# A change to a kernel

A Trainium2 kernel in raw Bass. Each change is traced through the code before it is run; then its result is given, and at the end why.

## The inputs

From the reference program:

~~~python
D_MODEL = 1024
BATCH = 1
SEQ = 512
DEPTH = 2
CHUNK = 128
A_HEADS = 4
A_HEAD_DIM = D_MODEL // 8
A_WIDTH = A_HEADS * A_HEAD_DIM
POOL_WINDOWS = (2, 4, 8, 16)
POOL_GROUPS = len(POOL_WINDOWS)
POOL_DIM = D_MODEL // 8
B_WIDTH = POOL_GROUPS * POOL_DIM
MIX_WIDTH = A_WIDTH + B_WIDTH
IN_WIDTH = 2 * A_WIDTH + B_WIDTH
CONV_DIM = D_MODEL
CONV_WIDTH = 31
FFN_DIM = ((8 * D_MODEL // 3 + 127) // 128) * 128
FFN_CONV_WIDTH = 3
DEEPNORM_ALPHA = (2 * DEPTH) ** 0.25
DEEPNORM_BETA = (8 * DEPTH) ** -0.25
ADA_INIT = 0.5
LN_EPS = 1e-5
N_EVEN = (DEPTH + 1) // 2
N_ODD = DEPTH // 2
_first_inputs = first_inputs
_narrow_inputs = first_inputs
GRID_W = 64
CTX_LEN = 256
HEAD_DIM = 64
MIX_WIDTH_2 = D_MODEL
A_HEADS_2 = MIX_WIDTH_2 // (2 * HEAD_DIM)
A_WIDTH_2 = A_HEADS_2 * HEAD_DIM
DECAY_LORA = 64
ICLR_LORA = 64
GATE_LORA = 128
B_HEADS = MIX_WIDTH_2 // (2 * HEAD_DIM)
B_KV_HEADS = 2
WINDOW = 128
BLOCK = 128
C_HEADS = MIX_WIDTH_2 // (2 * HEAD_DIM)
NA_KH = 8
def setup_inputs(seed=0):
    out = dict(first_inputs(seed))
    for name, value in second_inputs(seed + 1).items():
        if name != "x":
            out[name + "_2"] = value
    return out
def setup_inputs(seed=0):
    import zlib
    import numpy as np
    out = dict(_drawn_inputs(seed))
    spreads = {}
    factors = {'g_post_mix_2': 2.832,
     'g_post_ff_2': 2.887,
     'a_w2_2': 8.0,
     'a_a0_2': 5.018,
     'a_gn_w_2': 4.969,
     'a_gn_b_2': 8.0,
     'b_sink_2': 8.0,
     'c_rpb_2': 5.148,
     'd_q_gain_2': 8.0,
     'd_k_gain_2': 8.0}
    for name, (base, spread) in spreads.items():
        noise = np.random.default_rng([zlib.crc32(name.encode()), seed]).standard_normal(out[name].shape)
        drawn = base * np.exp(spread * noise) if base else spread * noise
        out[name] = __import__('jax').numpy.asarray(drawn.astype(out[name].dtype))
    for name, factor in factors.items():
        out[name] = (out[name] * factor).astype(out[name].dtype)
    return out
~~~

## The kernel

This version passes the check below. Parts that the changes do not touch are left out, as marked.

~~~python
from contextlib import contextmanager
import numpy as np
import concourse.bass as bass
from concourse import mybir
ALU = mybir.AluOpType
ACT = mybir.ActivationFunctionType
AX_X = mybir.AxisListType.X
F32 = mybir.dt.float32
F32R = mybir.dt.float32r
U8 = mybir.dt.uint8
P = 128
D = 1024
# ... lines 13 to 18 left out
BANK = 512
NBANK = 8
# ... lines 21 to 43 left out
PIECE = 1024
PIECES = 2
SIDE_BANK = 7
NROT = 7
# ... lines 48 to 83 left out
class WeightStream:
    def __init__(self, nc, drams, vectors):
# ... lines 86 to 90 left out
        self.hi_buf = nc.alloc_sbuf_tensor("weight_hi", [P, PIECES, PIECE], F32R)
# ... lines 92 to 103 left out
        for name, plan in MAIN:
            at = 0
            waiting = []
            for b, (_, nk, _, width) in enumerate(plan):
# ... lines 108 to 120 left out
                for n, (matrix, side) in enumerate(following):
                    nv = vectors[matrix].shape[2]
# ... lines 123 to 143 left out
        self.first_piece, self.slot, self.before = {}, [], []
# ... lines 145 to 169 left out
    def raw_piece(self, p):
        i, kind, at = self.pieces[p]
        _, n, width = self.blocks[i]
# ... lines 173 to 175 left out
        n = raw.shape[1] * width
        at = self.slot[p]
        flat = [x[:, 0:n] for x in self.third_buf] if at == PIECES else [x[:, at, 0:n] for x in (self.hi_buf, self.lo_buf)]
# ... lines 179 to 184 left out
        i, raw, (hi, _) = self.raw_piece(p)
# ... lines 186 to 211 left out
        i, raw, (hi, _) = self.raw_piece(p)
# ... lines 213 to 268 left out
def build(nc, dram, out_dram, debug=None):
    psum = nc.alloc_psum_tensor("banks", [P, NBANK * BANK], F32)
    ps = [psum[:, i * BANK:(i + 1) * BANK] for i in range(NBANK)]
# ... lines 272 to 276 left out
    def sb(name, shape, dt=F32):
        return nc.alloc_sbuf_tensor(unique(name), shape, dt)
# ... lines 279 to 301 left out
    weights = WeightStream(nc, dram, {name: silu_c1 if plan is ADA1 else silu_c2 for name, plan in ADAS.items()})
# ... lines 303 to 323 left out
    def side_sums(dve, *hosts):
# ... lines 325 to 327 left out
        dve.wait_ge(weights.side_used, max(sides_until[h] for h in hosts))
        for name, first, count in [x for h in hosts for x in SIDES[h]]:
            mod = mods[name]
            nv = mod.shape[2]
# ... lines 332 to 342 left out
    for name, plan in ADAS.items():
        side_base[name] = base
        base += 2 * len(plan) * mods[name].shape[2]
    sides_until, total = {}, 0
    for host, _ in MAIN:
        if host in SIDES:
            total += sum(count for _, _, count in SIDES[host])
            sides_until[host] = total
    def feature_products(pe, host, hT, segments, evacuated, g0=0, after_piece=None, lent=0, given_back=None):
        g = g0
        piece = 0
        for b, (_, _, _, width) in enumerate(dict(MAIN)[host]):
            for _ in range(width // P):
                hi, lo = weights.take(pe)
                for seg in segments(piece) if callable(segments) else segments:
                    if NROT <= g < NROT + lent:
                        pe.wait_ge(given_back, g - NROT + 1)
                    elif g >= NROT:
                        pe.wait_ge(evacuated, g - NROT + 1 - lent)
                    for k in range(DK):
                        last = three_products(ps[g % NROT][:, 0:seg.stop - seg.start], hi[:, k, :], lo[:, k, :],
                                              hT[0][:, k, seg], hT[1][:, k, seg], k == 0, k == DK - 1)
                    g += 1
                last.then_inc(weights.piece_used, 1)
                side_products(pe)
                if after_piece is not None:
                    after_piece(piece)
                piece += 1
        return g
    def token_products(pe, host, tiles, x, mm_done, evacuated, g0=0, by_tile=0):
        plan = dict(MAIN)[host]
        k_tiles = max(k + nk for k, nk, _, _ in plan)
        T = len(tiles)
        p = 0
        total = sum(nk // 2 for _, nk, _, _ in plan)
        for b, (k0, nk, c0, _) in enumerate(plan):
            n = c0 // BANK
            for at in range(0, nk, 2):
                if p >= total - by_tile:
                    continue
                hi, lo = weights.take(pe)
                done = k0 + at + 2 == k_tiles
                for i in range(T):
                    g = g0 + n * T + i
                    if k0 + at == 0 and g >= NROT:
                        pe.wait_ge(evacuated, g - NROT + 1)
                    for kk in range(2):
                        k = k0 + at + kk
                        xh, xl = x(p, kk, i)
                        out = ps[g % NROT][:, :]
                        one = nc.tensor.matmul(out, xh, hi[:, kk, :], start=(k == 0), stop=False)
                        weights.used_by(one)
                        nc.tensor.matmul(out, xl, hi[:, kk, :], start=False, stop=False)
                        last = nc.tensor.matmul(out, xh, lo[:, kk, :], start=False, stop=(k == k_tiles - 1))
                    if done:
                        last.then_inc(mm_done, 1)
                if done:
                    weights.owed = True
                else:
                    last.then_inc(weights.piece_used, 1)
                side_products(pe)
                p += 1
        if by_tile:
            held = [weights.take(pe) for _ in range(by_tile)]
            for e in range(by_tile):
                side_products(pe, weights.at["pe"] - by_tile + e)
            for i in range(T):
                g = g0 + n * T + i
                for e, (hi, lo) in enumerate(held):
                    for kk in range(2):
                        k = k_tiles - 2 * (by_tile - e) + kk
                        xh, xl = x(p + e, kk, i)
                        last = three_token_products(ps[g % NROT][:, :], xh, xl, hi[:, kk, :], lo[:, kk, :], k_tiles, k)
                    if e == by_tile - 1:
                        last.then_inc(mm_done, 1)
                    elif i == T - 1:
                        last.then_inc(weights.piece_used, 1)
            weights.owed = True
        else:
            weights.settle(pe)
        return g0 + (n + 1) * T
    def three_token_products(out, x_hi, x_lo, w_hi, w_lo, k_tiles, k):
# ... lines 425 to 430 stand in the diff
            self.plan = [(k0 + at) for k0, nk, _, _ in dict(MAIN)[host] for at in range(0, nk, 2)]
            slots = PIECES + (host in THIRD_SLOT)
            self.hi = sb("left_hi", [P, slots, 2, n_tok], F32R)
            self.lo = sb("left_lo", [P, slots, 2, n_tok], F32R)
            self.first = weights.first_piece[host]
        def share(self, p):
            k = self.plan[p]
            slot = weights.slot[self.first + p]
            return self.source(k), self.hi[:, slot], self.lo[:, slot]
        def __call__(self, p, kk, i):
            slot = weights.slot[self.first + p]
            cols = slice(i * P, (i + 1) * P)
            return self.hi[:, slot, kk, cols], self.lo[:, slot, kk, cols]
    def setup_stage():
        with stage():
            plan = ADAS[FIRST_ADA]
            blocks = sb("first_blocks", [P, len(plan), BLK])
            loaded, made, silu_done = sem("loaded"), sem("memset"), sem("silu_done")
            block_landed = [sem(f"block_landed{i}") for i in range(len(plan))]
            biased = sem("one_added_to_bias")
            mm_done, x_loaded, ones_made, summed = sem("mm_done"), sem("x_loaded"), sem("ones_made"), sem("block_summed")
            small = [(silu_c1[:, :, 0], dram["c1"]), (silu_c2[:], dram["c2"]), (ident[:], dram["identity"]), (head_ones[:], dram["head_ones"])]
            small += [(ada_bias[name], dram["bias_" + name]) for name in ADAS]
            small += [(gains[name][:], dram["gains_" + name]) for name in gains]
            with nc.Block() as block:
                @block.sync
                def _(sp):
                    for dst, src in small:
                        sp.dma_start(dst, src).then_inc(loaded, 16)
                    n = DK * 256
                    for i in range(len(plan)):
                        sp.dma_start(blocks[:, i, :], dram[FIRST_ADA][i * P * n:(i + 1) * P * n].rearrange("(p n) -> p n", p=P)).then_inc(block_landed[i], 16)
                    sp.dma_start(resid[:, CTX_T:TOK_T, :], dram["x"].rearrange("(t p) d -> p t d", p=P)).then_inc(x_loaded, 16)
                    sp.dma_start(resid[:, 0:CTX_T, :], dram["ctx"].rearrange("(t p) d -> p t d", p=P)).then_inc(x_loaded, 16)
                    weights.load(sp)
                    sp.wait_ge(loaded, len(small) * 16)
                    sp.wait_ge(x_loaded, 32)
                @block.scalar
                def _(act):
                    act.wait_ge(loaded, len(small) * 16)
                    nc.scalar.activation(silu_c1[:, :, 0], silu_c1[:, :, 0], ACT.Silu).then_inc(silu_done, 1)
                    nc.scalar.activation(silu_c2[:], silu_c2[:], ACT.Silu).then_inc(silu_done, 1)
                @block.tensor
                def _(pe):
                    pe.wait_ge(ones_made, 1)
                    for i in range(len(plan)):
                        pe.wait_ge(summed, DK * (i + 1))
                        for j in range(2):
                            for h in range(2):
                                last = nc.tensor.matmul(ps[SIDE_BANK][:, 2 * i + j:2 * i + j + 1], blocks[:, i, h * 256 + j * P:h * 256 + (j + 1) * P],
                                                        ones[:, 0:1], start=(h == 0), stop=(h == 1))
                    last.then_inc(mm_done, 1)
                @block.vector
                def _(dve):
                    nc.vector.memset(ones[:], 1.0).then_inc(ones_made, 1)
                    dve.wait_ge(loaded, len(small) * 16)
                    for name, bias in ada_bias.items():
                        for cols in ([slice(DK, 3 * DK)] if ADAS[name] is ADA1 else [slice(DK, 2 * DK), slice(4 * DK, 5 * DK)]):
                            nc.vector.tensor_scalar(bias[:, cols], bias[:, cols], 1.0, None, ALU.add).then_inc(biased, 1)
                    dve.wait_ge(biased, 8)
                    dve.wait_ge(silu_done, 2)
                    for i in range(len(plan)):
                        dve.wait_ge(block_landed[i], 16)
                        w = blocks[:, i, :].rearrange("p (k n) -> p k n", n=256)
                        for k in range(DK):
                            if k < 2:
                                ins = nc.vector.tensor_scalar(w[:, k, :], w[:, k, :], silu_c1[:, k, :], None, ALU.mult)
                            else:
                                dve.wait_ge(summed, DK * i + k - 1)
                                ins = nc.vector.scalar_tensor_tensor(out=w[:, k % 2, :], in0=w[:, k, :], scalar=silu_c1[:, k, :], in1=w[:, k % 2, :],
                                                                     op0=ALU.mult, op1=ALU.add)
                            ins.then_inc(summed, 1)
                    dve.wait_ge(mm_done, 1)
                    n = 2 * len(plan)
                    nc.vector.tensor_tensor(mods[FIRST_ADA][:, :, 0], ps[SIDE_BANK][:, 0:n], ada_bias[FIRST_ADA], ALU.add)
    def gate_rows_by_dma(pool, sources, spilled, landed):
        for r, cols in sources:
            pool.dma_start(gate_spill[r].rearrange("(f p) -> p f", p=P), cols, allow_slow_non_contiguous=True).then_inc(spilled, 16)
        pool.wait_ge(spilled, 16 * len(sources))
        for r, _ in sources:
            pool.dma_start(gate_rows[:, r, :], gate_spill[r].partition_broadcast(P)).then_inc(landed, 16)
    def to_features_stage(src, tiles, scale, shift, hT, t_base=0, rms=None, beside=None):
        segs = [(0, [t for t in tiles if t >= CTX_T]), (1, [t for t in tiles if t < CTX_T])]
        segs = [(v, ts) for v, ts in segs if ts]
        groups = [(f, v, ts) for f in range(DK) for v, ts in segs]
        by_scalar = [f % 2 == 1 for f, _, _ in groups]
        def so_far(g, scalar):
            return sum(x == scalar for x in by_scalar[:g + 1])
        with stage():
            mm_done, evac, evac_act, chained = sem("mm_done"), sem("evacuated"), sem("evacuated_by_scalar"), sem("vector_step")
            squared, normed, hi_made, lo_made = sem("squared"), sem("normed"), sem("hi_made"), sem("lo_made")
            act_chained, normed_act = sem("scalar_step"), sem("normed_by_scalar")
            if rms:
                scratch, hn, exact = rms
                stats = sb("sum_of_squares", [P, TOK_T])
                root = sb("root", [P, TOK_T])
            else:
                exact = sb("exact", [P, 4, BANK])
            x = hn if rms else src
            def place(g):
                f, v, ts = groups[g]
                cols = slice((ts[0] - t_base) * P, (ts[-1] + 1 - t_base) * P)
                return exact[:, g % 4, 0:len(ts) * P], hT[0][:, f, cols], hT[1][:, f, cols]
            with nc.Block() as block:
                if beside is not None:
                    block.sync(beside)
                @block.scalar
                def _(act):
                    if rms:
                        step = Chain(act, act_chained)
                        for t in tiles:
                            step(nc.scalar.activation(scratch[:], src[:, t, :], ACT.Square, accum_out=stats[:, t:t + 1]))
                        act.sem_inc(squared, 1)
                        act.wait_ge(squared, 2)
                        nc.scalar.activation(root[:, tiles[0]:tiles[-1] + 1], stats[:, tiles[0]:tiles[-1] + 1], ACT.Sqrt).then_inc(squared, 1)
                        act.wait_ge(chained, 1)
                        for t in tiles[1::2]:
                            nc.scalar.mul(hn[:, t, :], src[:, t, :], root[:, t:t + 1]).then_inc(normed_act, 1)
                    for g in range(len(groups) + 1):
                        if g < len(groups) and by_scalar[g]:
                            f, v, ts = groups[g]
                            act.wait_ge(mm_done, g + 1)
                            if g >= 4:
                                act.wait_ge(lo_made, g - 3)
                            nc.scalar.activation(place(g)[0], ps[g % NBANK][:, 0:len(ts) * P], ACT.Identity,
                                                 bias=shift(f, v), scale=scale(f, v)).then_inc(evac_act, 1)
                        if g >= 1:
                            x32, hi, _ = place(g - 1)
                            act.wait_ge(evac_act if by_scalar[g - 1] else evac, so_far(g - 1, by_scalar[g - 1]))
                            nc.scalar.copy(hi, x32).then_inc(hi_made, 1)
                @block.vector
                def _(dve):
                    step = Chain(dve, chained)
                    if rms:
                        t0, t1 = tiles[0], tiles[-1] + 1
                        dve.wait_ge(squared, 1)
                        nc.vector.tensor_scalar(stats[:, t0:t1], stats[:, t0:t1], 1.0 / D, RMS_EPS, ALU.mult, ALU.add).then_inc(squared, 1)
                        dve.wait_ge(squared, 3)
                        step(nc.vector.reciprocal(root[:, t0:t1], root[:, t0:t1]))
                        for t in tiles[::2]:
                            nc.vector.tensor_scalar(hn[:, t, :], src[:, t, :], root[:, t:t + 1], None, ALU.mult).then_inc(normed, 1)
                    for g in range(len(groups) + 2):
                        if g < len(groups) and not by_scalar[g]:
                            f, v, ts = groups[g]
                            dve.wait_ge(mm_done, g + 1)
                            if g >= 4:
                                dve.wait_ge(lo_made, g - 3)
                            nc.vector.tensor_scalar(place(g)[0], ps[g % NBANK][:, 0:len(ts) * P],
                                                    scale(f, v), shift(f, v), ALU.mult, ALU.add).then_inc(evac, 1)
                        if g >= 2:
                            x32, hi, lo = place(g - 2)
                            dve.wait_ge(hi_made, g - 1)
                            nc.vector.tensor_tensor(lo, x32, hi.bitcast(F32), ALU.subtract).then_inc(lo_made, 1)
# ... lines 584 to 589 stand in the diff
                        if g >= NBANK:
                            freed = by_scalar[g - NBANK]
                            pe.wait_ge(evac_act if freed else evac, so_far(g - NBANK, freed))
                        for i, t in enumerate(ts):
                            last = nc.tensor.transpose(ps[g % NBANK][:, i * P:(i + 1) * P], x[:, t, f * P:(f + 1) * P], ident[:])
                        last.then_inc(mm_done, 1)
    def out_product_ln_stage(name, source, g_row, b_row, gate):
        tiles = list(range(CTX_T, TOK_T))
        T = len(tiles)
        n_pieces = sum(nk // 2 for _, nk, _, _ in dict(MAIN)[name])
        with stage():
            left = LeftOperand(name, source, SEQ)
            lng, lnb = sb("ln_gain", [P, D]), sb("ln_bias", [P, D])
            gated = sb("gated", [P, 2, BANK])
            stats = sb("bn_stats", [P, T, 2, 6])
            mv = sb("mean_var", [P, T, 2])
            inv = sb("inv_std", [P, T])
            nmean = sb("minus_mean_over_std", [P, T])
            loaded, mm_done, evac = sem("loaded"), sem("mm_done"), sem("evacuated")
            chained, var_ready, root_ready = sem("vector_step"), sem("var_ready"), sem("root_ready")
            inv_ready, centred = sem("inv_ready"), sem("centred")
            scaled, biased = sem("scaled"), sem("biased")
            spilled, gate_landed = sem("gate_spilled"), sem("gate_row_landed")
            with nc.Block() as block:
                @block.sync
                def _(sp):
                    sp.dma_start(lng[:], rows(g_row)).then_inc(loaded, 16)
                    sp.dma_start(lnb[:], rows(b_row)).then_inc(loaded, 16)
                    weights.load(sp, name)
                @block.tensor
                def _(pe):
                    token_products(pe, name, tiles, left, mm_done, evac)
                @block.vector
                def _(dve):
                    step = Chain(dve, chained)
                    for p in range(n_pieces // 2 + 1):
                        weights.lo(dve, left.share(p))
                    p += 1
                    for n in range(2):
                        cols = slice(n * BANK, (n + 1) * BANK)
                        for i, t in enumerate(tiles):
                            if n == 0 and p < n_pieces:
                                weights.lo(dve, left.share(p))
                                p += 1
                            if n == 1 and i == 0:
                                while p < n_pieces:
                                    weights.lo(dve, left.share(p))
                                    p += 1
                            g = n * T + i
                            if g == 0:
                                dve.wait_ge(gate_landed, 16)
                            dve.wait_ge(mm_done, g + 1)
                            ins = nc.vector.tensor_tensor(gated[:, g % 2, :], ps[g % NROT][:], gate_rows[:, 0, cols], ALU.mult)
                            ins.then_inc(evac, 1)
                            dve.wait_ge(evac, g + 1)
                            step(nc.vector.scalar_tensor_tensor(out=resid[:, t, cols], in0=resid[:, t, cols], scalar=ALPHA,
                                                                in1=gated[:, g % 2, :], op0=ALU.mult, op1=ALU.add))
                            step(nc.vector.bn_stats(stats[:, i, n, :], resid[:, t, cols]))
                            if n == 1:
                                step(nc.vector.bn_aggr(mv[:, i, :], stats[:, i, :, :].rearrange("p a b -> p (a b)")))
                                nc.vector.tensor_scalar(inv[:, i:i + 1], mv[:, i, 1:2], LN_EPS, None, ALU.add).then_inc(var_ready, 1)
                    for i, t in enumerate(tiles):
                        dve.wait_ge(root_ready, i + 1)
                        step(nc.vector.reciprocal(inv[:, i:i + 1], inv[:, i:i + 1]))
                        nc.vector.scalar_tensor_tensor(out=nmean[:, i:i + 1], in0=mv[:, i, 0:1], scalar=-1.0,
                                                       in1=inv[:, i:i + 1], op0=ALU.mult, op1=ALU.mult).then_inc(inv_ready, 1)
                    dve.wait_ge(loaded, 32)
                    for i, t in enumerate(tiles):
                        dve.wait_ge(centred, i + 1)
                        nc.vector.tensor_tensor(resid[:, t, :], resid[:, t, :], lng[:], ALU.mult).then_inc(scaled, 1)
                        if i % 2:
                            dve.wait_ge(scaled, i + 1)
                            nc.vector.tensor_tensor(resid[:, t, :], resid[:, t, :], lnb[:], ALU.add)
                    side_sums(dve, name)
                @block.scalar
                def _(act):
                    for p in range(n_pieces):
                        weights.hi(act, left.share(p))
                    for i in range(T):
                        act.wait_ge(var_ready, i + 1)
                        nc.scalar.activation(inv[:, i:i + 1], inv[:, i:i + 1], ACT.Sqrt).then_inc(root_ready, 1)
                    for i, t in enumerate(tiles):
                        act.wait_ge(inv_ready, i + 1)
                        nc.scalar.activation(resid[:, t, :], resid[:, t, :], ACT.Identity, bias=nmean[:, i:i + 1],
                                             scale=inv[:, i:i + 1]).then_inc(centred, 1)
                @block.gpsimd
                def _(pool):
                    gate_rows_by_dma(pool, [(0, gate)], spilled, gate_landed)
                    pool.wait_ge(loaded, 32)
                    for i, t in enumerate(tiles[::2]):
                        pool.wait_ge(scaled, 2 * i + 1)
                        nc.gpsimd.tensor_tensor(resid[:, t, :], resid[:, t, :], lnb[:], ALU.add).then_inc(biased, 1)
    def out_product_ln_features_stage(name, x, g_row, b_row, gate, following, hT, affine, first_host):
        mod = mods[following]
        tiles = list(range(CTX_T, TOK_T))
        T = len(tiles)
        n_pieces = sum(nk // 2 for _, nk, _, _ in dict(MAIN)[name])
        HALF_F, PAIRS = DK // 2, T // 2
        PAIR_BANKS = ((1, 2, 3, 4), (5, 6, 0, 1))
        W = 2 * P
        with stage():
            left = LeftOperand(name, lambda k: x[:, k:k + 2, :], SEQ)
            gated = sb("gated", [P, 2, BANK])
            stats = sb("bn_stats", [P, T, 2, 6])
            mv = sb("mean_var", [P, T, 2])
            inv = sb("inv_std", [P, T])
            nmean = sb("minus_mean_over_std", [P, T])
            eps = sb("eps", [P, 1])
            warm = sb("root_of_eps", [P, 1])
            ln_cols = sb("ln_columns", [P, 2, DK])
            coef = sb("modulation_of_normed", [P, 2, DK])
            exact = [x[:, 4 * i:4 * i + 4, :].rearrange("p a (b n) -> p (a b) n", n=W) for i in range(PAIRS)]
            affine_loaded, cols_loaded = sem("affine_loaded"), sem("ln_columns_loaded")
            mm_done, evac, chained, eps_made = sem("mm_done"), sem("evacuated"), sem("vector_step"), sem("eps_made")
            var_ready, root_ready, inv_ready, centred = sem("var_ready"), sem("root_ready"), sem("inv_ready"), sem("centred")
            turned, coef_made = sem("turned"), sem("coefficients_made")
            mod_act, mod_dve, hi_made = sem("modulated_by_scalar"), sem("modulated_by_vector"), sem("features_hi_made")
            spilled, gate_landed = sem("gate_spilled"), sem("gate_row_landed")
            def place(pair, f0, n, to=None):
                cols = slice(pair * W, (pair + 1) * W)
                return exact[pair][:, f0:f0 + n, :] if to is None else to[:, f0:f0 + n, cols]
            def bank_part(pair, f):
                return ps[PAIR_BANKS[pair][f // 2]][:, (f % 2) * W:(f % 2 + 1) * W]
            with nc.Block() as block:
                @block.sync
                def _(sp):
                    sp.dma_start(affine[0][:], rows(g_row)).then_inc(affine_loaded, 16)
                    sp.dma_start(affine[1][:], rows(b_row)).then_inc(affine_loaded, 16)
                    for i, row in enumerate((g_row, b_row)):
                        sp.dma_start(ln_cols[:, i, :], dram[row].rearrange("(f p) -> p f", p=P), allow_slow_non_contiguous=True).then_inc(cols_loaded, 16)
                    weights.load(sp, name)
                    sp.wait_ge(affine_loaded, 32)
                @block.gpsimd
                def _(pool):
                    gate_rows_by_dma(pool, [(0, gate)], spilled, gate_landed)
                @block.tensor
                def _(pe):
                    token_products(pe, name, tiles, left, mm_done, evac, by_tile=2)
                    def turn(tile, fs):
                        pair = tile // 2
                        for f in fs:
                            to = bank_part(pair, f)[:, (tile % 2) * P:(tile % 2 + 1) * P]
                            last = nc.tensor.transpose(to, resid[:, tiles[tile], f * P:(f + 1) * P], ident[:])
# ... lines 733 to 738 stand in the diff
                    turn(1, range(DK))
                    pe.wait_ge(evac, 2 * T)
                    pe.wait_ge(centred, 3)
                    turn(2, range(DK - 2))
                    pe.wait_ge(centred, 4)
                    turn(3, range(DK - 2))
                    pe.wait_ge(mod_act, 2)
                    turn(2, range(DK - 2, DK))
                    turn(3, range(DK - 2, DK))
                @block.scalar
                def _(act):
                    def root(i):
                        act.wait_ge(var_ready, i + 1)
                        nc.scalar.activation(inv[:, i:i + 1], mv[:, i, 1:2], ACT.Sqrt, bias=eps[:, 0:1]).then_inc(root_ready, 1)
                    def centre(i):
                        act.wait_ge(inv_ready, i + 1)
                        tile = resid[:, tiles[i], :]
                        nc.scalar.activation(tile, tile, ACT.Identity, bias=nmean[:, i:i + 1], scale=inv[:, i:i + 1]).then_inc(centred, 1)
                    def modulate(pair, fs):
                        for f in fs:
                            act.wait_ge(turned, 4 * pair + f // 2 + 1)
                            nc.scalar.activation(place(pair, f, 1), bank_part(pair, f).unsqueeze(1), ACT.Identity,
                                                 bias=coef[:, 1, f:f + 1], scale=coef[:, 0, f:f + 1]).then_inc(mod_act, 1)
                    def split(pair, f):
                        if f < HALF_F:
                            act.wait_ge(mod_act, pair * HALF_F + f + 2)
                        else:
                            act.wait_ge(mod_dve, pair * HALF_F + f + 2 - HALF_F)
                        nc.scalar.copy(place(pair, f, 2, hT[0]), place(pair, f, 2)).then_inc(hi_made, 1)
                    for p in range(n_pieces):
                        weights.hi(act, left.share(p))
                    weights.hi_early(act, first_host)
                    act.wait_ge(eps_made, 1)
                    nc.scalar.activation(warm[:], eps[:], ACT.Sqrt)
                    for i in range(T):
                        root(i)
                        centre(i)
                    act.wait_ge(coef_made, 1)
                    modulate(0, range(HALF_F))
                    for f in range(0, DK, 2):
                        split(0, f)
                    modulate(1, range(HALF_F))
                    for f in range(0, DK, 2):
                        split(1, f)
                @block.vector
                def _(dve):
                    step = Chain(dve, chained)
                    def gate_and_add(n, i):
                        g = n * T + i
                        t, cols = tiles[i], slice(n * BANK, (n + 1) * BANK)
                        dve.wait_ge(mm_done, g + 1)
                        nc.vector.tensor_tensor(gated[:, g % 2, :], ps[g % NROT][:], gate_rows[:, 0, cols], ALU.mult).then_inc(evac, 1)
                        dve.wait_ge(evac, g + 1)
                        step(nc.vector.scalar_tensor_tensor(out=resid[:, t, cols], in0=resid[:, t, cols], scalar=ALPHA,
                                                            in1=gated[:, g % 2, :], op0=ALU.mult, op1=ALU.add))
                        step(nc.vector.bn_stats(stats[:, i, n, :], resid[:, t, cols]))
                    def modulate(pair, fs):
                        for f in fs:
                            dve.wait_ge(turned, 4 * pair + f // 2 + 1)
                            nc.vector.tensor_scalar(place(pair, f, 1), bank_part(pair, f).unsqueeze(1), coef[:, 0, f:f + 1], coef[:, 1, f:f + 1],
                                                    ALU.mult, ALU.add).then_inc(mod_dve, 1)
                    def split(pair, f):
                        dve.wait_ge(hi_made, 4 * pair + f // 2 + 1)
                        nc.vector.tensor_tensor(place(pair, f, 2, hT[1]), place(pair, f, 2), place(pair, f, 2, hT[0]).bitcast(F32), ALU.subtract)
                    nc.vector.memset(eps[:], LN_EPS).then_inc(eps_made, 1)
                    for p in range(n_pieces // 2 + 1):
                        weights.lo(dve, left.share(p))
                    p += 1
                    dve.wait_ge(gate_landed, 16)
                    for i in range(T):
                        if p < n_pieces:
                            weights.lo(dve, left.share(p))
                            p += 1
                        gate_and_add(0, i)
                    while p < n_pieces:
                        weights.lo(dve, left.share(p))
                        p += 1
                    weights.lo_early(dve, first_host)
                    side_sums(dve, name)
                    dve.wait_ge(cols_loaded, 32)
# ... lines 819 to 901 left out
        return sb("hT_hi", [P, DK, n_tok], F32R), sb("hT_lo", [P, DK, n_tok], F32R)
    def gate1(name):
        return mods[name][:, 2 * DK:3 * DK, 0]
    def sgu_pool_mixer(hT, out_stage):
        with stage():
# ... lines 907 to 912 left out
            with stage():
# ... lines 914 to 917 left out
                loaded, mm_done, evac = sem("loaded"), sem("mm_done"), sem("evacuated")
                chained, var_ready, root_ready, zeroed = sem("vector_step"), sem("var_ready"), sem("root_ready"), sem("zeroed")
                with nc.Block() as block:
# ... lines 921 to 930 left out
                    def _(pe):
                        g = token_products(pe, "ab_uv", lat_tiles, lambda p, kk, i: tuple(
                            h[:, k_of(p, kk), i * P:(i + 1) * P] for h in hT), mm_done, evac)
                        feature_products(pe, "ab_z", hT, [whole], evac, g0=g)
# ... lines 935 to 939 left out
                    def _(act):
                        for p in range(uv_pieces // 2 + 2):
                            weights.hi(act)
                        for g in range(12):
                            if g < 8:
                                act.wait_ge(mm_done, g + 1)
                                to = (u if g < 4 else v)[:, g % 4, :]
                                nc.scalar.activation(to, ps[g % NROT][:], ACT.Gelu_apprx_tanh).then_inc(evac, 1)
                            else:
                                act.wait_ge(weights.piece_used, uv_first + uv_pieces + g - 8 + 1)
                                nc.scalar.copy(z[:, g - 8, PAD:PAD + SEQ], ps[g % NROT][:]).then_inc(evac, 1)
# ... lines 951 to 958 left out
                    def _(dve):
# ... lines 960 to 962 left out
                        for t in range(LAT_T):
                            dve.wait_ge(evac, 4 + t + 1)
# ... lines 965 to 1043 left out
    def conformer_mixer(hT, affine, out_stage):
        HALF = CONV_W // 2
        with stage():
            zc = sb("conv_out", [P, DK, SEQ])
            with stage():
# ... lines 1049 to 1054 left out
                loaded, zeroed, mm_done, evac = sem("loaded"), sem("zeroed"), sem("mm_done"), sem("evacuated")
# ... lines 1056 to 1058 left out
                with nc.Block() as block:
# ... lines 1060 to 1069 left out
                    def _(pe):
                        def tap_products(j):
                            pe.wait_ge(diag_made, j + 1)
                            pe.wait_ge(evac, 2 * (j + 1))
# ... lines 1074 to 1082 left out
                        feature_products(pe, "cv_in", hT, [slice(0, SEQ)], evac, after_piece=after_piece)
                        tap_products(DK - 1)
                    @block.scalar
                    def _(act):
# ... lines 1087 to 1092 left out
                        for j in range(DK):
# ... lines 1094 to 1097 left out
                            if j >= 2:
                                act.wait_ge(evac, 2 * (j - 1))
# ... lines 1100 to 1109 left out
                    def _(dve):
# ... lines 1111 to 1134 left out
                        for j in range(DK):
# ... lines 1136 to 1140 left out
                            ins.then_inc(evac, 2)
                            dve.wait_ge(evac, 2 * (j + 1))
# ... lines 1143 to 1196 left out
    CTXS, HALVES = slice(0, CTX), (slice(0, BANK), slice(BANK, TOK))
# ... lines 1198 to 1201 left out
    def modulated2_stage(layer, at_shift, at_scale, tiles, hT, t_base, buffers, beside=None):
# ... lines 1203 to 1207 left out
    def out_product_rms_stage(name, source, tiles, gates, bring_back=None):
        T = len(tiles)
        pieces = sum(nk // 2 for _, nk, _, _ in dict(MAIN)[name])
        with stage():
# ... lines 1212 to 1220 left out
            with nc.Block() as block:
# ... lines 1222 to 1233 left out
                def _(act):
                    for n in range(2):
# ... lines 1236 to 1238 left out
                        for i in range(T):
                            g = n * T + i
                            act.wait_ge(mm_done, g + 1)
                            to = product[:, i, n * BANK:(n + 1) * BANK]
# ... lines 1243 to 1248 left out
                def _(dve):
                    step = Chain(dve, chained)
                    def times_gate(g):
                        n, i = divmod(g, T)
                        cols = slice(n * BANK, (n + 1) * BANK)
# ... lines 1254 to 1279 left out
    def ffn2_stages(layer, tiles):
# ... lines 1281 to 1283 left out
        with stage():
# ... lines 1285 to 1288 left out
            buffers = (area[:, 0:D], area[:, D:D + TOK_T * D].rearrange("p (t d) -> p t d", d=D),
                       area[:, (TOK_T + 1) * D:(TOK_T + 3) * D].rearrange("p (b n) -> p b n", n=BANK))
            with stage():
# ... lines 1292 to 1299 left out
                with stage():
# ... lines 1301 to 1303 left out
                    with nc.Block() as block:
# ... lines 1305 to 1311 left out
                        def _(act):
                            weights.hi(act)
                            for j in range(FFK):
# ... lines 1315 to 1317 left out
                                for s, seg in enumerate(segs):
                                    bank = ps[(j * len(segs) + s) % NROT][:, 0:seg.stop - seg.start]
                                    nc.scalar.activation(hidden(j - j % 2)[:, j % 2, seg], bank, ACT.Relu).then_inc(relu_done, 1)
# ... lines 1321 to 1335 left out
    def qkv_stage(qk_name, v_name, hT, raw, n_q, vtok, q_segs, q_scale=1.0):
        n_k = raw.shape[1] - n_q
        v_cols = vtok.shape[2]
        wide = v_cols == BANK
# ... lines 1340 to 1508 left out
    def rope_stage(raw):
        n = raw.shape[1]
# ... lines 1511 to 1539 left out
    def attention_stage(raw, k_tile, v_of, vtok, mixT, mix_at, jobs, mix_base=0, sink=None, mask=None, bias=None, park=False):
# ... lines 1541 to 1546 left out
        with stage():
# ... lines 1548 to 1566 left out
            def places(p, half):
                at, n = (p % 2) * 3 * BANK, lat_len(p)
                return [(at + BANK - n, at + BANK), (at + 2 * BANK, at + BANK + CTX)][half]
# ... lines 1570 to 1579 left out
            with nc.Block() as block:
# ... lines 1581 to 1645 left out
                def _(dve):
# ... lines 1647 to 1651 left out
                    def front(p):
                        (qt, lat, within), j = pairs[p]
                        at, n = (p % 2) * 3 * BANK, lat_len(p)
                        dve.wait_ge(scored, p + 1)
                        if mask is None and bias is None and sink is None:
                            both = psum[:, at:at + 3 * BANK].rearrange("p (h n) -> p h n", h=2)
                            nc.vector.tensor_reduce(top[:, p, :], both, AX_X, ALU.max, negate=True).then_inc(max_ready, 1)
                            return
                        both = psum[:, at + BANK:at + 2 * BANK].rearrange("p (h n) -> p h n", h=2)
# ... lines 1661 to 1747 left out
    def odd_mixer():
        jobs = [(CTX_T + n, LAT, None) for n in range(LAT_T)]
        mixT = sb("mixT", [P, DK, SEQ])
        with stage():
            raw_d = sb("qk_d", [P, 6, TOK])
            v_d = gate_rows[:, 1, 0:TOK_T * P].rearrange("p (t d) -> p t d", d=P)
            with stage():
                raw_c, v_c = sb("qk_c", [P, 8, TOK]), sb("v_c", [P, TOK_T, BANK])
# ... lines 1756 to 1768 left out
    def shifted_products_stage(name, hT, dests, mu_tiles, rcols, raw, park=None, meanwhile=None, tables=None, rotate=None):
        with stage():
# ... lines 1771 to 1774 left out
            if rotate is not None:
                x, (turn, cos, sin, part) = rotate
                lent = x.shape[1]
# ... lines 1778 to 1854 left out
    def even_mixer(mixT):
        flat2 = flat_of(gate_rows)
        with stage():
# ... lines 1858 to 1860 left out
            with stage():
                raw_b, v_b = sb("qk_b", [P, 6, TOK]), sb("v_b", [P, TOK_T, P])
                with stage():
# ... lines 1864 to 1868 left out
                    buffers = (flat2[:, 0:D], flat_of(mixT).rearrange("p (t d) -> p t d", d=D),
                               flat_of(raw_b)[:, 0:4 * BANK].rearrange("p (b n) -> p b n", n=BANK))
# ... lines 1871 to 2030 left out
    def scan_stage(r, y, v, kk, bb, kdir, run, gam, flat, flat2):
        with stage():
# ... lines 2033 to 2074 left out
            def pair(c, at, n=2 * CH):
                b = 2 * (c % 2) * BANK
                return psum[:, b:b + 2 * BANK].rearrange("p (r n) -> p r n", r=2)[:, :, at:at + n]
            def pair_squares(c, at):
                return pair(c, at).rearrange("p r (d n) -> p r d n", d=2)
            def state_pair(at):
                return psum[:, 6 * BANK:8 * BANK].rearrange("p (r n) -> p r n", r=2)[:, :, at:at + 2 * CH].rearrange("p r (d n) -> p r d n", d=2)
# ... lines 2082 to 2084 left out
            with nc.Block() as block:
# ... lines 2086 to 2253 left out
                def _(pe):
# ... lines 2255 to 2273 left out
                    def bank(b, m):
# ... lines 2275 to 2282 left out
                    def ak_rb(c):
# ... lines 2284 to 2287 left out
                        straight(bank(4, 0), [(of(kexp[c % 2]), of(aexp[c % 3]))])
                        straight(bank(4, 1), [(of(bexp[c % 2]), of(rc[c % 3]))]).then_inc(hh1_made, 1)
                    def b_k_turned(c):
                        if c >= 1:
                            pe.wait_ge(v_copied, c)
                        straight(bank(5, 0), [(of(bexp[c % 2]), lambda h, j: unit[h, :])])
                        straight(bank(5, 1), [(of(kexp[c % 2]), lambda h, j: unit[h, :])]).then_inc(hh2_made, 1)
                    def rk(c):
                        pe.wait_ge(masked1, c + 1)
                        straight(bank(4, 0), [(of(kexp[c % 2]), of(rc[c % 3]))]).then_inc(hh3_made, 1)
                    def v_turned(c):
                        pe.wait_ge(bk_copied, c + 1)
                        straight(bank(5, 0), [(lambda h, j: v[h, j % 2, tokens(j // 2, c)], lambda h, j: unit[h, :])]).then_inc(hh4_made, 1)
# ... lines 2301 to 2486 left out
def columns(v, *shape):
    v = np.asarray(v)
    return np.ascontiguousarray(v.reshape(-1, P).T)
def interleaved(w, half):
    a, b = w[..., :half], w[..., half:]
    n = half // P
    stacked = np.stack([a.reshape(*a.shape[:-1], n, P), b.reshape(*b.shape[:-1], n, P)], axis=-2)
    return stacked.reshape(*w.shape)
# ... lines 2495 to 2630 left out
def kernel(**inputs):
# ... lines 2632 to 2635 left out
    dram = {name: nc.dram_tensor(name, a.shape, mybir.dt.from_np(a.dtype), kind="ExternalInput").ap() for name, a in arrays.items()}
# ... lines 2637 to 2640 left out
~~~

## The check

Each version is built for the chip and then run in the instruction-level simulator with its race detector on. The run must end, and the outputs must be finite and agree with the reference within bounds. A version can fail by a data race, a semaphore race, a deadlock, NaN or inf, wrong values, a read of memory that it has not written, or a refusal by the build. The simulator fills memory that was never written with NaN and refuses most reads of bytes that still belong to an earlier tile.

## Change 1, to the kernel above

~~~diff
--- before.py
+++ after.py
@@ -425,6 +425,9 @@
         nc.tensor.matmul(out, x_hi, w_hi, start=(k == 0), stop=False)
         nc.tensor.matmul(out, x_lo, w_hi, start=False, stop=False)
         return nc.tensor.matmul(out, x_hi, w_lo, start=False, stop=(k == k_tiles - 1))
+    def spare_products(n, bank, x, w):
+        for _ in range(n):
+            nc.tensor.matmul(ps[bank][:, 0:w.shape[-1]], x, w, start=True, stop=True)
     class LeftOperand:
         def __init__(self, host, source, n_tok):
             self.source = source
@@ -584,6 +587,7 @@
                 @block.tensor
                 def _(pe):
                     if rms:
+                        spare_products(32, NBANK - 2, hT[0][:, 0, 0:P], hT[1][:, 0, 0:BANK])
                         pe.wait_ge(normed, len(tiles[::2]))
                         pe.wait_ge(normed_act, len(tiles[1::2]))
                     for g, (f, v, ts) in enumerate(groups):
@@ -733,6 +737,8 @@
                             weights.used_by(last)
                             if tile % 2 and f % 2:
                                 last.then_inc(turned, 1)
+                    pe.wait_ge(evac, T)
+                    spare_products(20, 3, hT[0][:, 0, 0:P], hT[1][:, 0, :])
                     pe.wait_ge(centred, 1)
                     turn(0, range(DK))
                     pe.wait_ge(centred, 2)
~~~

### Trace

1. Hunk by hunk.
- Hunk 1 adds `spare_products(n, bank, x, w)`: `n` matmuls into `ps[bank][:, 0:w.shape[-1]]`, each `start=True, stop=True`, with no wait and no increment.
- Hunk 2, tensor queue of `to_features_stage`, `rms` only: 32 matmuls into bank `NBANK - 2` = 6, reading `hT[0][:, 0, 0:128]` and `hT[1][:, 0, 0:512]`, before the `normed` waits.
- Hunk 3, tensor queue of `out_product_ln_features_stage`: `pe.wait_ge(evac, T)` with T = 4, then 20 matmuls into bank 3 reading `hT[0][:, 0, 0:128]` and `hT[1][:, 0, :]`, before `centred` 1.

2. Are the operands legal? The hT buffers come from `sb("hT_hi", [P, DK, n_tok], F32R)` and its `hT_lo` partner. Stationary is 128x128 and moving is 128x512, both F32R in SBUF, the pairing `feature_products` already uses. Output is 512 fp32, exactly one 2 KiB bank. In hunk 3 the width is n_tok. The stage fills columns up to `(pair + 1) * W` = 512, and `cv_in` reads `slice(0, SEQ)`, consistent with 512. The allocating call is left out.

3. Is bank 3 free in hunk 3? `token_products` puts g = n*4 + i in bank g % 7: g = 0..7 occupy banks 0,1,2,3,4,5,6,0. Bank 3 belongs to g = 3 alone. The vector queue reads it in `gate_and_add(0, 3)`, whose multiply does `.then_inc(evac, 1)` as the fourth increment. `evac >= 4` therefore means that read has completed. Later reads in `gate_and_add` use banks 4, 5, 6, 0, and side products use bank 7, so these do not collide with bank 3.

4. Can that wait deadlock? `evac` 4 needs `mm_done` 4, from matmuls PE already issued, plus `gate_landed` and the `lo` pieces, none of which depends on the new code. The existing `pe.wait_ge(evac, 2 * T)` comes later on the same queue. Nothing clears `evac`, and its sole printed producer is the vector queue.

5. Does the delay break `weights.owed`? `token_products` ends with `weights.owed = True`, and `turn` calls `weights.used_by(last)`. The spare matmuls do not take the increment, so it still rides on the first transpose, which already stood behind `centred` 1. Counts stay the same.

6. Does bank 3 get consumed wrongly? Pair 0 uses banks (1,2,3,4): f = 4, 5 land in bank 3. `turn(0, ...)` and `turn(1, ...)` fill all 512 columns on the same queue after the spares. PE matmuls start and complete in program order by the Trainium skill's TensorE page, so transposes overwrite the spare data before `turned` lets anyone read. Transposes do not accumulate onto it.

7. Do hT reads in hunk 3 race its writes? hT[0] is written by `split` on scalar after `mod_act` or `mod_dve`, which follow `turned`, which PE raises after the spares. hT[1] is written after `hi_made`. Both writes are ordered behind the reads.

8. Same question for hunk 2. First trip: g = 0 gives `mm_done` 1 after the spares; scalar writes `hi` only after `evac` 1, which waited on `mm_done` 1. `lo` follows `hi_made`. The normalising work writes `scratch`, `stats`, `root` and `hn`; the visible `buffers` are carved from `area`, or from gate rows, mixT and raw_b, not hT. Bank 6: group 6 transposes there later on the same queue; group 14 waits for group 6's evacuation. No other printed queue touches bank 6 before `mm_done` 7, so no bank conflict.

9. Do the hT bytes hold anything before the spares? In hunk 3 the printed lines do not show whether hT is the mixer's own already filled input. In hunk 2 the stage is the writer of hT, so at its first call the bytes are whatever lay there: a static allocation over a region that earlier stages may have used. If never written, the read meets NaN. The callers' allocations are left out, so this is neither proved nor closed.

10. Could leftover values reach an output? Bank 6 and bank 3 are wholly replaced in the columns read, as step 6 showed; in hunk 2 the transposes fill exactly the `len(ts) * P` columns that evacuation reads.

11. Weighing: ordering, banks, counts and operands close. The riskiest access is hunk 2's read of hT ahead of this stage's own write; its ordering closes through `last.then_inc(mm_done, 1)`, while its initial content rests on earlier use of that memory. A pass is forecast, with an unwritten read the chief alternative.

Verdict before the run: it passes the check (chance of passing: 63 in 100).

### Result

The version read memory that it had not written, or went out of bounds.

~~~text
RuntimeError: Attempt to read data for sbuf tensor hT_hi.2 (id: 119) accessed memory that's potentially conflicting with
  - ffn_hidden.2 (line 278, 
~~~

## Trying a fix

Step 9 leaves this open: `hT_hi.2` (id 119) is a destination, still holding `ffn_hidden.2` bytes, likely at hunk 2's `hT[0][:, 0, 0:P]`. The message is cut after "line 278". The spares need operands already written; `ident` is, from `setup_stage`. Hunk 3 also reads a destination.

~~~diff
--- before.py
+++ after.py
@@ -588,5 +588,5 @@
                 def _(pe):
                     if rms:
-                        spare_products(32, NBANK - 2, hT[0][:, 0, 0:P], hT[1][:, 0, 0:BANK])
+                        spare_products(32, NBANK - 2, ident[:], ident[:])
                         pe.wait_ge(normed, len(tiles[::2]))
                         pe.wait_ge(normed_act, len(tiles[1::2]))
@@ -739,5 +739,5 @@
                                 last.then_inc(turned, 1)
                     pe.wait_ge(evac, T)
-                    spare_products(20, 3, hT[0][:, 0, 0:P], hT[1][:, 0, :])
+                    spare_products(20, 3, ident[:], ident[:])
                     pe.wait_ge(centred, 1)
                     turn(0, range(DK))
~~~

Both calls now read only `ident`, loaded before `setup_stage` ends and already an operand of the transposes in both stages; no printed later line writes it. Each spare matmul covers 128 columns of its bank, later replaced where read. Counts, waits and space stay the same. The left-out allocation of `ident` is likely plain F32, as the matmuls of `setup_stage` are, so a refused operand is a small risk, as is another hidden fault. Chance of passing: 90 in 100.

The patched version passed the check.

The pass confirms that operands written beforehand close the fault; the patched version was not run on a chip. The patch cures it: no spare matmul reads a destination any more. Both calls changed together, so the run does not show that hunk 3 needed its edit. The spares' `hT` operands and, if `ident` is 128 columns wide as its use suggests, the 512-column moving operand are given up.

## Why change 1 failed

The deciding rule comes from the check: most reads of bytes that still belong to an earlier tile are refused. Before the change, the printed lines of `to_features_stage` had no read of `hT` on the tensor queue; the vector queue's `hi.bitcast(F32)` read waited for `hi_made`. By the printed code only the checker objects: the spare products are overwritten before use. No chip run was made.

The trace in hindsight. Step 9 found the likely line, hunk 2's read of `hT`, and then let it go; the message names the tensor but is cut before it could name the reading instruction. It wrote that "the bytes are whatever lay there: a static allocation over a region that earlier stages may have used", but followed only "If never written, the read meets NaN". Reuse was treated as possible safety, although the check refuses that case as well. Step 11 repeated this: "its initial content rests on earlier use of that memory".

The printed code pointed to the opposite forecast, though the callers' allocations of `hT` are left out: `place` returns `hT` as the target of the copy and the subtract. In a freshly allocated `hT`, the early read fails whether the bytes are NaN or another tile's.

Steps 8 and 10 hold on ordering and on bank 6, but they answer a race question and an output question, not who wrote the operand. Hunk 3's doubt, also left open in step 9, stays open.

To carry over. When filler matmuls or other reads are added ahead of a stage's waits, check that the bytes each operand reads were written under its own name earlier; a filler matmul that reads an output buffer which nothing has yet filled under its own name fails whether the buffer's bytes are unwritten or left by another tile, even if the product is discarded.
